# A change to a kernel

A Trainium2 kernel in Tile. Each change is traced through the code before it is run; then its result is given, and at the end why.

## The inputs

From the reference program:

~~~python
D_MODEL = 1024
BATCH = 1
SEQ = 512
DEPTH = 2
MLA_HEADS = 8
QK_NOPE_DIM = 64
QK_ROPE_DIM = 32
V_HEAD_DIM = 64
Q_LORA_RANK = 256
KV_LORA_RANK = 128
QK_HEAD_DIM = QK_NOPE_DIM + QK_ROPE_DIM
D_ATTN = MLA_HEADS * V_HEAD_DIM
ROPE_THETA = 10000.0
Q_BLOCK = 128
SSD_HEADS = 8
SSD_HEAD_DIM = 64
SSD_GROUPS = 2
SSD_STATE = 128
CONV_WIDTH = 4
CHUNK = 128
D_SSD = SSD_HEADS * SSD_HEAD_DIM
D_CONV = D_SSD + 2 * SSD_GROUPS * SSD_STATE
D_MIX = D_ATTN + D_SSD
D_IN = Q_LORA_RANK + KV_LORA_RANK + QK_ROPE_DIM + D_SSD + D_CONV + SSD_HEADS
D_FF = ((-(-8 * D_MODEL // 3) + 255) // 256) * 256
N_MOD = 6
EPS = 1e-6
kernel_name = "hymba_mla_ssd_adaln_block"
~~~

The reference program's inputs, by name, type and shape:

~~~text
x: float32 [1, 512, 1024]
c: float32 [1, 1024]
positions: int32 [1, 512]
norm1_w: float32 [2, 1024]
norm2_w: float32 [2, 1024]
w_ada: float32 [2, 1024, 6144]
b_ada: float32 [2, 6144]
w_in: float32 [2, 1024, 1960]
q_a_norm_w: float32 [2, 256]
w_q_up: float32 [2, 256, 768]
kv_a_norm_w: float32 [2, 128]
w_kv_up: float32 [2, 128, 1024]
q_nope_norm_w: float32 [2, 64]
q_pe_norm_w: float32 [2, 32]
k_nope_norm_w: float32 [2, 64]
k_pe_norm_w: float32 [2, 32]
conv_w: float32 [2, 4, 1024]
conv_b: float32 [2, 1024]
dt_bias: float32 [2, 8]
a_log: float32 [2, 8]
d_skip: float32 [2, 8]
ssd_norm_w: float32 [2, 512]
w_out: float32 [2, 1024, 1024]
w_gate_up: float32 [2, 1024, 5632]
w_down: float32 [2, 2816, 1024]
~~~

## The kernel

This version passes the check below. Parts that the changes do not touch are left out, as marked.

~~~python
from contextlib import ExitStack, contextmanager, nullcontext
import numpy as np
import concourse.bass as bass
import concourse.tile as tile
from concourse import mybir
from concourse._compat import with_exitstack
F32 = mybir.dt.float32
F32R = mybir.dt.float32r
BF16 = mybir.dt.bfloat16
I32 = mybir.dt.int32
AF = mybir.ActivationFunctionType
ALU = mybir.AluOpType
AX = mybir.AxisListType
PSUM = bass.MemoryType.PSUM
DRAM = bass.MemoryType.DRAM
PLAN = {
    'AD': 0x40220,
    'AGH': 1,
    'N': (5, 1),
    'NZ': (1, 0),
    'AP': (41, 27),
    'AS2': 8210,
    'WW': 18,
    'GE': (2, 2),
    'GS': (13, 2),
    'ZM': (0x1f1, 0xd7),
    'AU': 0xdf3,
    'GX': (13, 30),
    'ZL': (3, 4),
    'SA': (33, 55),
    'CP': (0x10, 0x7a),
# ... lines 32 to 43 left out
    'ON': (17, 55),
    'LT': (31, 7),
    'AM': (1, 0),
    'SD': (46, 25),
    'RX': (24, 21),
    'MP': (1, 1),
    'AR': (0x1, 0x1),
    'XL': (144, 88),
    'DD': (44, 4),
    'GL': (105, 20),
    'SM': (16, 42),
    'RD': (27, 22),
    'BD': (22, 45),
# ... lines 57 to 71 left out
P = 128
S = 512
D = 1024
KT = D // P
L = 2
H = 8
NOPE = 64
ROPE = 32
QKD = NOPE + ROPE
QR = 256
KVR = 128
NCH = S // P
DFF = 2816
FT = DFF // P
EPS = 1e-6
SCALE = QKD ** -0.5
MASKV = -3.0e38
B_IN, B_UP, B_OUT, B_GU, B_DN = 0, 16, 19, 27, 71
NBLK = 93
NR = 424
# ... lines 92 to 96 left out
MAGIC = 12582912.0
TWO_PI = 6.283185307179586
def _two_pi_parts():
    parts, rest = [], TWO_PI
    for n in (9, 20, 31):
        q = float(np.round(rest * 2.0 ** n) / 2.0 ** n)
        parts.append(q)
        rest -= q
    rest += 2.4492935982947064e-16
    parts.append(float(np.float32(rest)))
    return parts
HP = 400
FULL = slice(0, S)
HALVES = (slice(0, S // 2), slice(S // 2, S))
class Tensor:
    def __init__(self, tc):
        self.tc, self.pinned, self.now = tc, False, 0.0
    def _put(self, ins, t):
        if self.pinned:
            self.tc.keep_in_program_order(ins)
            self.now += t
    def matmul(self, out, lhsT, rhs, **kw):
        n = rhs.free_size() / 2400
        if lhsT.free_size() == 64:
            n *= 0.63
        self._put(self.tc.nc.tensor.matmul(out, lhsT, rhs, **kw), 4 * n if rhs.dtype == F32 else n)
    def transpose(self, out, in_, eye):
        self._put(self.tc.nc.tensor.transpose(out, in_, eye), 0.116)
class Kept:
    def __init__(self, tc, eng):
        self.tc, self.eng, self.kept = tc, eng, False
    def __getattr__(self, name):
        f = getattr(self.eng, name)
        def call(*args, **kw):
            i = f(*args, **kw)
            if self.kept:
                self.tc.keep_in_program_order(i)
            return i
        return call
INF = float("inf")
class Stream:
    def __init__(self, steps):
        self.steps = steps
        self.step()
    def step(self):
        self.ready = next(self.steps, None)
def drive(te, streams, back):
    te.pinned = True
    while streams:
        for s in streams + [back]:
            if s.ready is not None and s.ready() <= te.now:
                s.step()
                break
        else:
            te.now = min(s.ready() for s in streams + [back] if s.ready is not None)
            assert te.now < INF
        streams = [s for s in streams if s.ready is not None]
    te.pinned = False
@with_exitstack
def trunk(ctx, tc, xin, cin, pos, eye, consts, small, wada, ws, out):
    nc = tc.nc
    ve, se, ge = Kept(tc, nc.vector), Kept(tc, nc.scalar), nc.gpsimd
    te = Tensor(tc)
    cp = ctx.enter_context(tc.tile_pool(name="cp", bufs=1))
    wp = ctx.enter_context(tc.tile_pool(name="wp", bufs=3))
    tp = ctx.enter_context(tc.tile_pool(name="tp", bufs=3))
    dp = ctx.enter_context(tc.tile_pool(name="dp", bufs=1, space=DRAM))
    pools = {}
    def T(name, shape=None, dt=F32, tag="t", pool=tp, **k):
        return pool.tile(shape or [P, S], dt, name=name, tag=tag, **k)
    def tiny(name, n, bufs=2):
        return tp.tile([P, n], F32, name=name, tag="y" + name.split("_")[0], bufs=bufs)
    def bank(tag, name):
        return pools[tag].tile([P, S], F32, name=name, tag=tag)
    @contextmanager
    def psum(name, **tags):
        with ExitStack() as st:
            for t, n in tags.items():
                pools[t] = st.enter_context(tc.tile_pool(name=f"{name}{t}", bufs=n, space=PSUM, reuse_waits="tile"))
            yield
    ki = cp.tile([P, P], F32, name="ki")
    kc = cp.tile([P, NK], F32, name="kc")
    ones = cp.tile([P, P], F32, name="ones")
    cb = cp.tile([P, D], F32, name="cb")
    posi = cp.tile([P, NCH], I32, name="posi")
    xT = cp.tile([P, KT, S], F32, name="xT")
    sm = [cp.tile([P, NSM], F32, name=f"sm{l}") for l in range(L)]
    ident = ki
    def xload(sl):
        for k in range(0, KT, 2):
            nc.sync.dma_start(xT[:, k:k + 2, sl], xin[:, k:k + 2, sl])
# ... lines 188 to 196 left out
    eps = cp.tile([P, 1], F32, name="eps")
    ve.memset(eps, EPS)
    idb = cp.tile([P, P], BF16, name="idb")
    mkb = cp.tile([P, 4, P], BF16, name="mkb")
    cs2 = cp.tile([P, NCH, 2, 16], F32, name="cs2")
    sn2 = cp.tile([P, NCH, 2, 16], F32, name="sn2")
    def exp_ln_tables():
        tc.keep_in_program_order(nc.scalar.preload_act_table_set("natural_log_exp_and_others"))
    ang, kh = (cp.tile([P, NCH * 16], F32, name=n) for n in ("ang", "kh"))
# ... lines 206 to 213 left out
        ve.tensor_scalar(kk, kk, MAGIC, None, op0=ALU.subtract)
        ve.tensor_scalar(kh, kk, MAGIC * 2048.0, MAGIC * 2048.0, op0=ALU.add, op1=ALU.subtract)
        ve.tensor_tensor(kl, kk, kh, op=ALU.subtract)
        cs = _two_pi_parts()
# ... lines 218 to 221 left out
        ve.tensor_scalar(kk, kk, MAGIC, None, op0=ALU.subtract)
# ... lines 223 to 228 left out
        ve.tensor_tensor(ang, ang, kl, op=ALU.add)
        ve.tensor_scalar(ang, ang, pi, -pi, op0=ALU.min, op1=ALU.max)
    def sines():
        v4 = lambda t: t.rearrange("p (c f) -> p c f", f=16)
        se.activation(sn2[:, :, 0, :], v4(kh), AF.Sin, scale=-1.0)
        se.activation(sn2[:, :, 1, :], v4(kh), AF.Sin)
        se.activation(cs2[:, :, 0, :], v4(ang), AF.Sin)
    def wsplit(raw, name, n, eng=None):
        hi = wp.tile([P, 8, P], F32R, name=f"hi{name}", tag="hi")
        lo = wp.tile([P, 8, P], F32R, name=f"lo{name}", tag="lo")
        se.copy(hi[:, :n], raw[:, :n])
        (eng or ve).tensor_tensor(lo[:, :n], raw[:, :n], hi[:, :n].bitcast(F32), op=ALU.subtract)
        return hi, lo
    def slab(raw, src, name, n, eng=None):
        r2, hi, lo = (t.rearrange("p a b -> p (a b)")[:, 0:n] for t in (
            raw, wp.tile([P, 8, P], F32R, name=f"hi{name}", tag="hi"), wp.tile([P, 8, P], F32R, name=f"lo{name}", tag="lo")))
        nc.sync.dma_start(r2, src[:, 0:n])
        se.copy(hi, r2)
        (eng or ve).tensor_tensor(lo, r2, hi.bitcast(F32), op=ALU.subtract)
        return hi, lo
    def wraw(name):
        return wp.tile([P, 8, P], F32, name=f"raw{name}", tag="raw", bufs=3)
    def wload(l, b, n=8, dst=None, eng=None, scale=None):
        raw = wraw(f"{l}_{b}")
        nc.sync.dma_start(raw[:, :n], ws[l, b].rearrange("p (k m) -> p k m", m=P)[:, :n])
        if scale is not None:
            hi, lo = dst or (wp.tile([P, 8, P], F32R, name=f"{t}{l}_{b}", tag=t) for t in ("hi", "lo"))
            se.activation(hi, raw[:, :n], AF.Identity, scale=scale)
            ve.scalar_tensor_tensor(lo, raw[:, :n], scale, hi.bitcast(F32), op0=ALU.mult, op1=ALU.subtract)
            return hi, lo
        return wsplit(raw, f"{l}_{b}", n, eng)
    def mm3(ps, whi, wlo, xhi, xlo, start, stop, **kw):
        te.matmul(ps, whi, xhi, start=start, stop=False, **kw)
        te.matmul(ps, whi, xlo, start=False, stop=False, **kw)
        te.matmul(ps, wlo, xhi, start=False, stop=stop, **kw)
    def mmrow(ps, h, w, k, c):
        cs = slice(c * P, c * P + P)
        te.matmul(ps[:, 0:NR], h[0][:, k, cs], w[0], start=k == 0, stop=False)
        te.matmul(ps[:, 0:NR], h[1][:, k, cs], w[0], start=False, stop=False)
        te.matmul(ps[:, 0:NR], h[0][:, k, cs], w[1], start=False, stop=k == KT - 1)
    mods = [cp.tile([P, 48], F32, name=f"mods{l}") for l in range(L)]
    gn = [cp.tile([P, 16], F32, name=f"gn{l}") for l in range(L)]
# ... lines 271 to 284 left out
    def ada_fin(l, a, b):
        m = mods[l][:, a:b]
        ve.tensor_tensor(m, m, sm[l][:, C_BADA + a:C_BADA + b], op=ALU.add)
        if a // 8 in (1, 4):
            o = a % 8 + (0 if a // 8 == 1 else 8)
            nw = sm[l][:, C_N1 + o:C_N1 + o + b - a]
            ve.scalar_tensor_tensor(gn[l][:, o:o + b - a], m, 1.0, nw, op0=ALU.add, op1=ALU.mult)
    ada_q = []
    def ada_some(n, pool=None, pin=None):
        for _ in range(n):
            if ada_q:
                l, t = ada_q.pop(0)
                raw = None
                if pool is not None:
                    raw = pool.tile([P, 8, P], F32, name=f"rawa{l}_{t}", tag="rawa", bufs=2)
                ada1(l, t, raw, pin)
                if t % 8 == 7:
                    ada_fin(l, t - 7, t + 1)
# ... lines 303 to 305 left out
        se.activation(y, x, AF.Ln, scale=scale, bias=eps)
        se.activation(y, y, AF.Exp, scale=-0.5)
# ... lines 308 to 314 left out
        ve.scalar_tensor_tensor(y if out is None else out, a, 1.5, y, op0=ALU.add, op1=ALU.mult)
    class Norm:
        def __init__(self, l, which):
            self.l, self.which, self.nm = l, which, f"{l}{which}"
            self.acc = cp.tile([P, S], F32, name=f"acc{self.nm}", tag="acc")
        def add(self, k, sl, eng=None, first=None, last=None):
            x = xT[:, k, sl]
            if first if first is not None else k == 0:
                se.activation(self.acc[:, sl], x, AF.Square)
                return
            n = sl.stop - sl.start
            sq = T(f"sq{self.nm}{k}_{sl.start}")[:, 0:n]
            se.activation(sq, x, AF.Square)
            last = last if last is not None else k == KT - 1
            (ve if last else eng or ge).tensor_tensor(self.acc[:, sl], self.acc[:, sl], sq, op=ALU.add)
        def scale(self, sl, ps=None, rb=None):
            n = sl.stop - sl.start
            nm = f"{self.nm}_{sl.start}"
            if ps is None:
                ps = bank("ms", f"nst{nm}")
                te.matmul(ps[:, 0:n], ones, self.acc[:, sl], start=True, stop=True)
                rb = ps[:, n:2 * n]
            a = T(f"na{nm}")
            rsqrt(a[:, n:2 * n], ps[:, 0:n], 1.0 / D, nm, a[:, 0:n], rb)
            return rb
        def hidden(self, h, sl):
            self.apply(h, self.scale(sl), sl)
        def apply(self, h, rb, sl, ks=range(KT)):
            for k in ks:
                hid(self.l, self.which, h, k, rb, sl)
    def hid(l, which, h, k, rb, sl=slice(0, S), eng=None):
        o = 0 if which == 1 else 8
        so = (0 if which == 1 else 24) + k
        sh = mods[l][:, so:so + 1]
        hh, hl = h
        t = T(f"ht{l}{which}{k}_{sl.start}")
        n = sl.stop - sl.start
        ve.scalar_tensor_tensor(t[:, :n], xT[:, k, sl], gn[l][:, o + k:o + k + 1], rb[:, :n], op0=ALU.mult, op1=ALU.mult)
        se.activation(hh[:, k, sl], t[:, :n], AF.Identity, bias=sh)
        if eng is not None:
            u = T(f"hu{l}{which}{k}_{sl.start}")[:, :n]
            se.activation(u, t[:, :n], AF.Identity, bias=sh)
            return eng.tensor_tensor(hl[:, k, sl], u, hh[:, k, sl].bitcast(F32), op=ALU.subtract)
        return ve.scalar_tensor_tensor(hl[:, k, sl], t[:, :n], sh, hh[:, k, sl].bitcast(F32), op0=ALU.add, op1=ALU.subtract)
    hid_hl = (cp.tile([P, KT, S], F32R, name="hh"), cp.tile([P, KT, S], F32R, name="hl"))
    def split(hi, lo, src, eng=None):
        se.copy(hi, src)
        (eng or ve).tensor_tensor(lo, src, hi.bitcast(F32), op=ALU.subtract)
    def mtile(l, b, h, name, eng=None):
        hi, lo = wload(l, b, eng=eng)
        ps = bank("mm", name)
        for k in range(KT):
            mm3(ps, hi[:, k, :], lo[:, k, :], h[0][:, k, :], h[1][:, k, :], k == 0, k == KT - 1)
        return ps
    def mtiles_halves(l, bs, h, names):
        ws_ = [wload(l, b) for b in bs]
        pss = [bank("mm", n) for i, n in enumerate(names)]
        for sl in HALVES:
            for k in range(KT):
                for (hi, lo), ps in zip(ws_, pss):
                    mm3(ps[:, sl], hi[:, k, :], lo[:, k, :], h[0][:, k, sl], h[1][:, k, sl], k == 0, k == KT - 1)
        return pss
    def mixer(l, h, rows, first):
        s_ = sm[l]
        with tc.tile_pool(name=f"mx{l}", bufs=1) as mp:
            xbc = mp.tile([P, 8, S], F32, name=f"xbc{l}")
            qT = mp.tile([P, H, S], F32, name=f"qT{l}")
            kT = mp.tile([P, H, S], F32, name=f"kT{l}")
            v = mp.tile([P, NCH, S], F32, name=f"v{l}")
            mix = hid_hl
            nfirst = PLAN['N'][l]
            nz = PLAN['NZ'][l]
            zA = mp.tile([P, nz, S], F32, name=f"zA{l}") if nz else None
            zs = {8 + i: zA[:, i, :] for i in range(nz)}
            dtr = mp.tile([P, NCH, H], F32, name=f"dtr{l}")
            ard = dp.tile([4, 8 * P], F32, name=f"ard{l}", tag="ard")
            dt, acs, eacs, dec, cd = (mp.tile([P, 32], F32, name=f"{n}{l}") for n in ("dt", "acs", "eacs", "dec", "cd"))
            def decays():
                c8 = lambda t: t.rearrange("p (c h) -> p c h", h=H)
                tt = T(f"steps{l}")
                u, e_, w_, d_, z_, adt = (tt[:, 32 * i:32 * i + 32] for i in range(6))
                arT = tt[0:32, 192:192 + P]
                ve.tensor_tensor(c8(u), dtr, s_[:, C_DTB:C_DTB + H].unsqueeze(1).broadcast_to([P, NCH, H]), op=ALU.add)
                ve.scalar_tensor_tensor(e_, u, -1.0, u, op0=ALU.mult, op1=ALU.min)
                se.activation(e_, e_, AF.Exp)
                ve.tensor_scalar(w_, e_, 1.0, None, op0=ALU.add)
                ve.tensor_scalar(d_, w_, 1.0, None, op0=ALU.subtract)
                se.activation(w_, w_, AF.Ln)
                ve.tensor_scalar(z_, d_, 0.0, None, op0=ALU.is_equal)
                ve.tensor_tensor(d_, d_, z_, op=ALU.add)
                ve.tensor_tensor(w_, w_, z_, op=ALU.add)
                ve.reciprocal(d_, d_)
                ve.tensor_tensor(w_, w_, d_, op=ALU.mult)
                ve.tensor_tensor(w_, w_, e_, op=ALU.mult)
                ve.scalar_tensor_tensor(dt, u, 0.0, w_, op0=ALU.max, op1=ALU.add)
                se.activation(z_[:, 0:H], s_[:, C_AL:C_AL + H], AF.Exp)
                ve.scalar_tensor_tensor(c8(adt), c8(dt), -1.0, z_[:, 0:H].unsqueeze(1).broadcast_to([P, NCH, H]),
                                        op0=ALU.mult, op1=ALU.mult)
                yield after(0, PLAN['AP'][l])
                aps = bank("ms", f"aps{l}")
                te.matmul(aps[:, 0:32], tri, adt, start=True, stop=True)
                te.matmul(aps[:, 32:64], ones, adt, start=True, stop=True)
                te.matmul(aps[0:32, 64:64 + P], adt, tri, start=True, stop=True)
                ve.tensor_copy(acs, aps[:, 0:32])
                ve.tensor_tensor(dec, aps[:, 32:64], acs, op=ALU.subtract)
                ve.tensor_copy(arT, aps[0:32, 64:64 + P])
                se.activation(cd, aps[:, 32:64], AF.Exp)
                se.activation(dec, dec, AF.Exp)
                se.activation(eacs, acs, AF.Exp)
                nc.sync.dma_start(ard.rearrange("c (h s) -> (c h) s", h=8), arT)
            def after(t, d=0):
                t = (t or te.now) + d
                return lambda: t
            got = {"act": 0, "x": None, "z": None, "edge": True}
            nrm, kept = Norm(l, 2), {}
            def dense():
                tiles = [(t, B_IN + 4 + t) for t in range(nfirst, 12)]
                w = {}
                def load(i):
                    if i < len(tiles) and i not in w:
                        w[i] = wload(l, tiles[i][1], eng=ge if PLAN['ZM'][l] & 1 << tiles[i][0] else None)
                for i, (t, b) in enumerate(tiles):
                    got["edge"] = True
                    yield after(0) if t < 8 + nz else (lambda: 0 if "v" in got else INF)
                    got["edge"] = False
# ... lines 440 to 451 left out
                    else:
                        z = zs[t]
                        se.copy(z, ps)
                        e = T(f"ze{l}{t}")
                        se.activation(e, ps, AF.Exp, scale=-1.0)
                        se.activation(e, e, AF.Ln, bias=1.0)
                        se.activation(e, e, AF.Exp, scale=-1.0)
                        ge.tensor_tensor(z, z, e, op=ALU.mult)
                    if t == 7:
                        got["x"] = te.now + PLAN['GX'][l] / 10
                got["z"] = te.now + PLAN['ZL'][l]
                got["edge"] = True
                yield lambda: max(got.get((n, c), INF) for n in ("am", "sm") for c in range(2))
                for _ in out_proj(l, mix, nrm, HALVES[0], kept):
                    yield after(0)
            def silu(t):
                tc.keep_in_program_order(se.activation(t, t, AF.Silu))
                got["act"] = te.now + PLAN['SA'][l]/10 + t.free_size() / 1200
            def conv(t, ps):
                a = xbc[:, t, :]
                cw = lambda j: s_[:, C_CW + 4 * t + j:C_CW + 4 * t + j + 1]
                se.activation(a, ps, AF.Identity, bias=s_[:, C_CB + t:C_CB + t + 1], scale=cw(3))
                for j in (2, 1, 0):
                    d = 3 - j
                    if j == 2 and PLAN['CP'][l] & 1 << t:
                        y = T(f"cv{l}{t}")
                        se.activation(y, ps, AF.Identity, scale=cw(j))
                        ge.tensor_tensor(a[:, d:], a[:, d:], y[:, :S - d], op=ALU.add)
                        continue
                    ve.scalar_tensor_tensor(a[:, d:], ps[:, :S - d], cw(j), a[:, d:], op0=ALU.mult, op1=ALU.add)
            with tc.tile_pool(name=f"up{l}", bufs=2) as up, psum(f"u{l}", mm=2, ms=2, at=4):
                def one(name, shape, dt=F32):
                    return up.tile(shape, dt, name=f"{name}{l}", tag=name, bufs=1)
                rws = [up.tile([P, 2, NR], F32, name=f"rw{l}{i}", tag="row", bufs=3) for i in range(2)]
                lv, ly = one("lv", [P, 12]), one("ly", [P, 12])
                for c, ps in enumerate(rows()):
                    rw = rws[c // 2][:, c % 2, :]
                    (ve.tensor_copy if PLAN['RW'][l] & 1 << c else se.copy)(rw, ps[:, 0:NR])
                    jk = up.tile([P, S], F32, name=f"jl{l}{c}", tag="lsq", bufs=PLAN['LQ'])
# ... lines 491 to 494 left out
                for c in range(NCH):
# ... lines 496 to 499 left out
                    hi, lo = one(f"lh{c}", [P, 3 * P], F32R), one(f"ll{c}", [P, 3 * P], F32R)
                    split(hi, lo, tps[:, 0:3 * P])
                    lat.append((hi, lo))
                ksq = T(f"ksq{l}", [P, NCH, 32])
# ... lines 504 to 522 left out
                def rope(x, cw, sw, shape, name, re=ve):
                    a = T(f"rp{name}", [P] + shape)
                    cwb, swb = cw.broadcast_to([P] + shape), sw.broadcast_to([P] + shape)
                    re.tensor_tensor(a[:, :, 0:16], x[:, :, 16:32], swb[:, :, 0:16], op=ALU.mult)
                    re.tensor_tensor(a[:, :, 16:32], x[:, :, 0:16], swb[:, :, 16:32], op=ALU.mult)
                    re.tensor_tensor(x, x, cwb, op=ALU.mult)
                    re.tensor_tensor(x, x, a, op=ALU.add)
# ... lines 530 to 534 left out
                def up3(ps, c, i, w, gs, start, stop):
                    hi, lo = (t[:, i * P:i * P + P] for t in lat[c])
                    te.matmul(ps, hi, w[0][:, gs], start=start, stop=False)
                    te.matmul(ps, lo, w[0][:, gs], start=False, stop=False)
                    te.matmul(ps, hi, w[1][:, gs], start=False, stop=stop)
                def heads(src, dst, col, cs, nm):
                    for g in range(2):
                        tq = bank("ms", f"t{nm}{g}")
                        for j in range(4):
                            te.transpose(tq[0:QKD, j * P:j * P + P], src[:, 4 * g + j, :], ident)
                        d = dst[0:QKD, 4 * g:4 * g + 4, cs]
                        t4 = tq[0:QKD, :].rearrange("p (a b) -> p a b", b=P)
                        se.activation(d, t4, AF.Identity, scale=s_[0:QKD, col:col + 1])
                def kv_up(c):
                    cs = slice(c * P, c * P + P)
                    kr = up.tile([P, 2 * NR], F32, name=f"kr{l}{c}", tag="row", bufs=3)
# ... lines 551 to 567 left out
                def q_up(c):
                    cs = slice(c * P, c * P + P)
                    qr = up.tile([P, 2 * NR], F32, name=f"qr{l}{c}", tag="row", bufs=3)
# ... lines 571 to 623 left out
            with tc.tile_pool(name=f"s2{l}", bufs=2) as sp, psum(f"v{l}", ms=2, sc=2, pt=1, op=1, mm=2):
                zB = sp.tile([P, 4 - nz, S], F32, name=f"zB{l}", tag="zB", bufs=1)
                zs.update({8 + nz + i: zB[:, i, :] for i in range(4 - nz)})
                def bc(t, c):
                    return t[:, 8 * c:8 * c + 8].unsqueeze(2).broadcast_to([P, 8, 64])
                def v8(t):
                    return t.rearrange("p (h d) -> p h d", d=64)
                def chunk(c):
                    return slice(c * P, c * P + P)
# ... lines 633 to 635 left out
                def scores(c, h0, g):
# ... lines 637 to 641 left out
                    if c == 0:
                        te.matmul(sc, idb, mkb.rearrange("p a b -> p (a b)"), start=True, stop=True)
                    for e in range(g):
                        te.matmul(scv[:, e, :], qT[0:QKD, h0 + e, chunk(c)], kT[0:QKD, h0 + e, 0:n],
                                  start=c > 0, stop=c == 0, skip_group_check=c == 0)
                        if c > 0:
                            te.matmul(scv[:, e, n - P:n], idb, mkb[:, 0, :], start=False, stop=True)
                    nm = T(f"nm{l}{c}{h0}", [P, 4], tag="nm", bufs=4)
                    ve.tensor_reduce(nm[:, 0:g], scv, axis=AX.X, op=ALU.max, negate=True)
                    p = sp.tile([P, S], F32, name=f"p{l}{c}{h0}", tag="p", bufs=3)
                    for e in range(g):
                        se.activation(p[:, e * n:e * n + n], scv[:, e, :], AF.Exp, bias=nm[:, e:e + 1],
                                      accum_out=sums[c][:, h0 + e:h0 + e + 1])
                    probs[c, h0] = p
                def turn(c, h0, g):
                    p, m = probs[c, h0], g * (c + 1) * P
                    pt = bank("pt", f"pt{l}{c}{h0}")
                    for kb in range(m // P):
                        te.transpose(pt[:, kb * P:kb * P + P], p[:, kb * P:kb * P + P], ident)
                    pT = sp.tile([P, S], F32, name=f"pT{l}{c}{h0}", tag="pT", bufs=3)
                    (ve.tensor_copy if PLAN['PT'][l] & 1 << items.index((c, h0, g)) else se.copy)(pT[:, :m], pt[:, :m])
                    probs[c, h0] = pT
                def values(c, h0, g):
# ... lines 665 to 667 left out
                    for hp in range(h0 - h0 % 2, h0 + g, 2):
                        for kb in range(c + 1):
                            for hh in (hp, hp + 1):
                                pT, o = (probs[c, hh], 0) if g == 1 else (probs[c, h0], (hh - h0) * n)
                                te.matmul(ops[c][64 * (hh % 2):64 * (hh % 2) + 64, hp * 64:hp * 64 + P],
                                          v[:, kb, hh * 64:hh * 64 + 64], pT[:, o + kb * P:o + kb * P + P],
                                          start=kb == 0, stop=kb == c)
                    if h0 + g == H:
# ... lines 676 to 701 left out
                def norms():
                    for what, c in (("r", 0), ("r", 1), ("m", 0), ("r", 2), ("m", 1), ("r", 3), ("m", 2), ("m", 3)):
                        if what == "r":
# ... lines 705 to 708 left out
                            se.copy(wide.rearrange("p a (j d) -> p a j d", d=64),
                                    rs.rearrange("p (a j) -> p a j", j=2).unsqueeze(3).broadcast_to([P, 4, 2, 64]))
                            yield after(0, PLAN['RX'][l] / 10)
                            ps = bank("ms", f"rp{l}{c}")
                            for t in range(4):
                                te.transpose(ps[:, t * P:t * P + P], qT[:, t, chunk(c)], ident)
                            se.copy(r, ps.rearrange("p (a b) -> p a b", b=P))
                            got["r", c] = te.now
                        else:
                            yield lambda: got.get(("on", c), INF) if got["z"] else INF
                            split(mix[0][:, 0:4, chunk(c)], mix[1][:, 0:4, chunk(c)], on[c], ge if PLAN['MP'][l] else ve)
                            got["am", c] = te.now + PLAN['AM'][l] / 10
                ar, xdt, br, ys, state = {}, {}, {}, {}, {}
                def ssd_decay(c):
                    a = ar[c] = sp.tile([P, 8, P], F32, name=f"ar{l}{c}", tag="ar", bufs=1)
                    nc.sync.dma_start(a.rearrange("p h s -> p (h s)"), ard[c:c + 1, :].partition_broadcast(P))
                def ssd_decay2(c):
                    a = ar[c]
                    if c > 0:
                        for j in range(2):
                            pp = slice(64 * j, 64 * j + 64)
                            se.activation(xbc[pp, 4:8, chunk(c - 1)], a[pp, j:8:2, :], AF.Exp)
                    for hh in range(H):
                        ve.tensor_scalar(a[:, hh, :], a[:, hh, :], acs[:, 8 * c + hh:8 * c + hh + 1], 0.0,
                                         op0=ALU.subtract, op1=ALU.min)
                    se.activation(a, a, AF.Exp)
                def ssd_rows(c):
                    ps = bank("ms", f"xr{l}{c}")
                    for t in range(4):
                        te.transpose(ps[:, t * P:t * P + P], xbc[:, t, chunk(c)], ident)
                    xdt[c] = sp.tile([P, S], F32, name=f"xdt{l}{c}", tag="xdt", bufs=1)
                    ve.tensor_tensor(v8(xdt[c]), v8(ps), bc(dt, c), op=ALU.mult)
                def ssd_cb(c):
                    cs = chunk(c)
                    ps = bank("ms", f"cbp{l}{c}")
                    for g in range(2):
                        te.matmul(ps[:, g * P:g * P + P], xbc[:, 4 + g, cs], xbc[:, 6 + g, cs], start=True, stop=True)
                    if c < NCH - 1:
                        for g in range(2):
                            te.transpose(ps[:, 256 + g * P:256 + g * P + P], xbc[:, 4 + g, cs], ident)
                        br[c] = sp.tile([P, 256], F32, name=f"br{l}{c}", tag="br", bufs=1)
                    cbm = sp.tile([P, 2, P], F32, name=f"cbm{l}{c}", tag="cbm", bufs=1)
                    ve.tensor_tensor(cbm, ps[:, 0:256].rearrange("p (g s) -> p g s", g=2),
                                     tri.unsqueeze(1).broadcast_to([P, 2, P]), op=ALU.mult)
                    for g in range(2):
                        (ge if PLAN['AR'][l] & 1 << g else ve).tensor_tensor(ar[c][:, 4 * g:4 * g + 4], ar[c][:, 4 * g:4 * g + 4],
                                                        cbm[:, g:g + 1].broadcast_to([P, 4, P]), op=ALU.mult)
                    if c < NCH - 1:
                        se.copy(br[c], ps[:, 256:512])
                def ssd_diag(c):
                    ps = bank("ms", f"yps{l}{c}")
                    for hh in range(H):
                        te.matmul(ps[64 * (hh % 2):64 * (hh % 2) + 64, hh // 2 * P:hh // 2 * P + P],
                                  xdt[c][:, hh * 64:hh * 64 + 64], ar[c][:, hh, :], start=True, stop=True)
                    y = ys[c] = sp.tile([P, 4, P], F32, name=f"y{l}{c}", tag="y")
                    for t in range(4):
                        ve.scalar_tensor_tensor(y[:, t, :], xbc[:, t, chunk(c)], s_[:, C_DSK + t:C_DSK + t + 1],
                                                ps[:, t * P:t * P + P], op0=ALU.mult, op1=ALU.add)
                def ssd_carry(c):
                    ps = bank("ms", f"yo{l}{c}")
                    for t in range(4):
                        te.matmul(ps[:, t * P:t * P + P], state[c][:, t * P:t * P + P], xbc[:, 6 + t // 2, chunk(c)],
                                  start=True, stop=True)
                    y2 = T(f"y2{l}{c}", [P, 4, P])
                    ve.tensor_tensor(y2, ps.rearrange("p (a b) -> p a b", b=P), xbc[:, 4:8, chunk(c - 1)], op=ALU.mult)
                    ge.tensor_tensor(ys[c], ys[c], y2, op=ALU.add)
                def ssd_state(c):
                    xdd = sp.tile([P, S], F32, name=f"xdd{l}{c}", tag="xdd", bufs=1)
                    ge.tensor_tensor(v8(xdd), v8(xdt[c]), bc(dec, c), op=ALU.mult)
                    ps = bank("ms", f"sps{l}{c}")
                    for g in range(2):
                        te.matmul(ps[:, 256 * g:256 * g + 256], br[c][:, g * P:g * P + P],
                                  xdd[:, 256 * g:256 * g + 256], start=True, stop=True)
                    st = state[c + 1] = sp.tile([P, S], F32, name=f"st{l}{c}", tag="st")
                    if c == 0:
                        ve.tensor_copy(st, ps)
                    else:
                        ge.tensor_tensor(v8(st), v8(state[c]), bc(cd, c), op=ALU.mult)
                        ve.tensor_tensor(st, st, ps, op=ALU.add)
                def gate(c):
                    y, cs = ys[c], chunk(c)
                    for i, (z, a, b) in enumerate(((zA, 0, nz), (zB, nz, 4))):
                        if b > a:
                            (ge if PLAN['GE'][l] & 1 << i else ve).tensor_tensor(y[:, a:b], y[:, a:b], z[:, :, cs], op=ALU.mult)
                    se.activation(xbc[:, 0:4, cs], y, AF.Square)
                    sq = xbc[:, 0:4, cs].rearrange("p (g u) s -> p u g s", u=2)
                    (ge if PLAN['GS'][l] & 1 << c else ve).tensor_tensor(sq[:, 0], sq[:, 0], sq[:, 1], op=ALU.add)
                def finish(c):
                    y, cs = ys[c], chunk(c)
                    ps = bank("ms", f"gn{l}{c}")
                    sq = xbc[:, 0:4, cs].rearrange("p (g u) s -> p u g s", u=2)
                    te.matmul(ps[:, 0:256], ones, sq[:, 0], start=True, stop=True)
                    r, w = T(f"gr{l}{c}"), T(f"gw{l}{c}", [P, 4, P])
                    rsqrt(r[:, 256:512], ps[:, 0:256], 1.0 / 256, f"g{l}{c}", r[:, 0:256])
                    for t in range(4):
                        ve.scalar_tensor_tensor(w[:, t, :], y[:, t, :], s_[:, C_SNW + t:C_SNW + t + 1],
                                                r[:, 256 + t // 2 * P:256 + t // 2 * P + P], op0=ALU.mult, op1=ALU.mult)
                    split(mix[0][:, 4:8, cs], mix[1][:, 4:8, cs], w, ge)
                def states():
                    yield lambda: INF if got["x"] is None else got["x"]
                    silu(xbc)
                    exp_ln_tables()
                    yield after(0, PLAN['XL'][l] / 10)
                    d = te.now + PLAN['DD'][l] / 10
                    ssd_decay(0)
                    ssd_decay2(0)
                    for c in range(NCH):
                        ssd_rows(c)
                        r = te.now
                        if c > 0:
                            yield lambda: INF if got["z"] is None else max(got["z"], y)
                            gate(c - 1)
                            y = te.now + PLAN['GL'][l]/10
                        yield after(d)
                        ssd_cb(c)
                        b = te.now
                        if c > 0:
                            yield after(y)
                            finish(c - 1)
                            got["sm", c - 1] = te.now + PLAN['SM'][l] / 10
                        yield after(max(r + PLAN['RD'][l] / 10, b + PLAN['BD'][l] / 10))
                        ssd_diag(c)
                        y = te.now + PLAN['YD'][l] / 10
                        if c < NCH - 1:
                            d = te.now + PLAN['DD'][l] / 10
                            ssd_decay(c + 1)
                        if c > 0:
                            yield after(st)
                            ssd_carry(c)
                            y = te.now + PLAN['YC'][l] / 10
                        if c < NCH - 1:
                            ssd_decay2(c + 1)
                            yield after(r + PLAN['RS'][l] / 10)
                            ssd_state(c)
                            st = te.now + PLAN['ST'][l] / 10
                            yield after(0)
                    c = NCH - 1
                    yield after(y)
                    gate(c)
                    yield after(te.now, PLAN['GL'][l]/10)
                    finish(c)
                got["v"] = True
                pace = PLAN['PACE'][l] / 100
                sts = [Stream(states()), Stream(norms()), Stream(attention())]
                drive(te, [sts[int(i)] for i in f"{PLAN['OR'][l]:03}"], back)
                while back.ready is not None:
                    back.step()
        return mix, nrm, {m: kept[m] for m in list(kept)[-3:]}
    def out_proj(l, mix, nrm, sl, kept):
        n = sl.stop - sl.start
        old = list(kept)
        for i, m in enumerate(old + [m for m in range(KT) if m not in old]):
            if m not in kept:
                kept[m] = wload(l, B_OUT + m, eng=ge if (PLAN['OB'][l] if sl.start else PLAN['OA'][l]) & 1 << i else None)
            hi, lo = kept[m]
            nm = f"ops{l}{m}_{sl.start}"
# ... lines 865 to 867 left out
            for k in range(KT):
                mm3(ps, hi[:, k, :], lo[:, k, :], mix[0][:, k, sl], mix[1][:, k, sl], k == 0, k == KT - 1)
                if k < KT - 1:
                    yield
# ... lines 872 to 875 left out
    def ffn(l, h):
        with tc.tile_pool(name=f"ff{l}", bufs=1) as fp:
            ah = fp.tile([P, FT, S], F32R, name=f"ah{l}")
            al = fp.tile([P, FT, S], F32R, name=f"al{l}")
# ... lines 880 to 883 left out
            def gu(i):
                return pre[i] if i < nh else mtile(l, B_GU + i, h, f"gup{l}{i}", ge if PLAN['FW'][l] & 1 << i % 4 else None)
            for f in range(FT):
                sg = T(f"sg{l}{f}")
# ... lines 888 to 898 left out
            def blk(n):
                if n // 8 not in cur:
                    cur[n // 8] = wload(l, B_DN + n // 8, eng=ge if PLAN['FD'][l] & 1 << n // 8 % 4 else None)
                hi, lo = cur[n // 8]
                return hi[:, n % 8, :], lo[:, n % 8, :]
            nrm = Norm(l + 1, 1) if l + 1 < L else None
            def down(ps, m, sl, ks):
                for k in ks:
                    hi, lo = blk(m * FT + k)
                    mm3(ps, hi, lo, ah[:, k, sl], al[:, k, sl], k == 0, k == FT - 1)
            def add(ps, m, sl):
                x = xT[:, m, sl]
                ve.scalar_tensor_tensor(x, ps, mods[l][:, 40 + m:41 + m], x, op0=ALU.mult, op1=ALU.add)
                if nrm is None:
                    nc.sync.dma_start(out[:, m, sl], x)
# ... lines 914 to 941 left out
    for l in range(L):
        if l == 0:
            with tc.tile_pool(name="s0", bufs=6) as s0, psum("s", ms=1, st=NCH + NC0):
                sps = [bank("st", f"st{i}") for i in range(NCH + NC0)]
                nst = bank("ms", "nst0")
                def warm(n):
                    for _ in range(n):
                        te.matmul(sps[-1][:, 0:P], ones, ones, start=True, stop=True)
                nrm = Norm(0, 1)
                rs0 = s0.tile([P, S], F32, name="rs0", bufs=1)
                h = hid_hl
                wk0 = ws[0, 0:7].rearrange("b p m -> (b p m)").rearrange("(k p m) -> k p m", p=P, m=7 * P)
                def squares(sl):
                    sq = s0.tile([P, KT, S // 2], F32, name=f"sq01{sl.start}", tag="sq", bufs=2)
                    for k in range(0, KT, 2):
                        x = xT[:, k:k + 2, sl]
                        if sl.start and k > 2:
                            ve.tensor_tensor(sq[:, k:k + 2], x, x, op=ALU.mult)
                        else:
                            se.activation(sq[:, k:k + 2], x, AF.Square)
                    return sq
                def stat(sl, sq):
                    for k in range(KT):
                        te.matmul((nst if sl.start else sps[-2])[:, 0:S // 2], ones, sq[:, k], start=k == 0, stop=k == KT - 1)
                def scale(sl):
                    nrm.scale(sl, nst if sl.start else sps[-2], rs0[:, sl])
                nw1 = sm[0][:, C_N1:C_N1 + 8]
                gb = s0.tile([P, 8], F32, name="gb", bufs=1)
                def load(k):
                    for t in (8 + k, k):
                        ada1(0, t, s0.tile([P, 8, P], F32, name=f"raws{t}", tag="raws"))
                        m = mods[0][:, t:t + 1]
                        if t < 8:
                            ve.tensor_tensor(m, m, sm[0][:, C_BADA + t:C_BADA + t + 1], op=ALU.add)
                        else:
                            ve.scalar_tensor_tensor(gn[0][:, k:k + 1], m, nw1[:, k:k + 1], gb[:, k:k + 1], op0=ALU.mult, op1=ALU.add)
                    return slab(wraw(f"k{k}"), wk0[k], f"k{k}", NS0)
                def mms(k, w, sl):
                    hi, lo = w
                    for c in range(sl.start // P, sl.stop // P):
                        mmrow(sps[c], h, (hi[:, 0:NR], lo[:, 0:NR]), k, c)
                    for i in range(NC0):
                        cs = slice(NR + i * P, NR + i * P + P)
                        mm3(sps[NCH + i][:, sl], hi[:, cs], lo[:, cs], h[0][:, k, sl], h[1][:, k, sl],
                            k == 0 and sl.start == 0, k == KT - 1, skip_group_check=True)
# ... lines 987 to 1017 left out
            def rows():
                return sps[:NCH]
            def first(t):
                return sps[NCH + t] if t < NC0 else mtile(0, B_IN + 4 + t, h, f"wps0{t}", eng=ge)
        else:
            def rows():
                pss = [bank("at", f"rps{l}{c}") for c in range(NCH)]
                sl = [slab(wraw(f"r{l}{j}"), ws[l, j], f"r{l}{j}", 2 * NR, ge) for j in range(3)]
                def run(j, cs):
                    for i in range(2):
                        for c in cs:
                            mmrow(pss[c], h, [t[:, i * NR:i * NR + NR] for t in sl[j]], 2 * j + i, c)
# ... lines 1030 to 1037 left out
            def first(t):
                return mtile(l, B_IN + 4 + t, h, f"wps{l}{t}", eng=ge)
        mix, nrm, kept = mixer(l, h, rows, first)
# ... lines 1041 to 1068 left out
    def cols(v):
        return v.reshape(-1, P).T
# ... lines 1071 to 1097 left out
        def mt(w):
            k, m = w.shape
            return w.reshape(k // P, P, m // P, P).transpose(2, 1, 0, 3)
# ... lines 1101 to 1123 left out
def kernel(**inputs):
# ... lines 1125 to 1128 left out
    for name, a in _pack(inputs):
        arrays[name] = a
        args.append(nc.dram_tensor(name, a.shape, mybir.dt.from_np(a.dtype), kind="ExternalInput").ap())
    args.append(nc.dram_tensor("out", (P, KT, S), F32, kind="ExternalOutput").ap())
# ... lines 1133 to 1138 left out
~~~

## The check

Each version is built for the chip and then run in the instruction-level simulator with its race detector on. The run must end, and the outputs must be finite and agree with the reference within bounds. A version can fail by a data race, a semaphore race, a deadlock, NaN or inf, wrong values, a read of memory that it has not written, or a refusal by the build. The simulator fills memory that was never written with NaN and refuses most reads of bytes that still belong to an earlier tile. Tile gives a tile its slot at its first write; tiles of one tag take their slots in the order in which the code first writes them, while other ready work may be reordered; a deadlock over slots is found when the kernel is built.

## Change 1, to the kernel above

~~~diff
--- before.py
+++ after.py
@@ -14,15 +14,13 @@
 PSUM = bass.MemoryType.PSUM
 DRAM = bass.MemoryType.DRAM
 PLAN = {
-    'AD': 0x40220,
+    'AD': 0,
     'AGH': 1,
     'N': (5, 1),
     'NZ': (1, 0),
     'AP': (41, 27),
     'AS2': 8210,
     'WW': 18,
-    'GE': (2, 2),
-    'GS': (13, 2),
     'ZM': (0x1f1, 0xd7),
     'AU': 0xdf3,
     'GX': (13, 30),
@@ -47,7 +45,6 @@
     'SD': (46, 25),
     'RX': (24, 21),
     'MP': (1, 1),
-    'AR': (0x1, 0x1),
     'XL': (144, 88),
     'DD': (44, 4),
     'GL': (105, 20),
@@ -388,7 +385,7 @@
             zs = {8 + i: zA[:, i, :] for i in range(nz)}
             dtr = mp.tile([P, NCH, H], F32, name=f"dtr{l}")
             ard = dp.tile([4, 8 * P], F32, name=f"ard{l}", tag="ard")
-            dt, acs, eacs, dec, cd = (mp.tile([P, 32], F32, name=f"{n}{l}") for n in ("dt", "acs", "eacs", "dec", "cd"))
+            dt, acs, nacs, dec, dtd, cd = (mp.tile([P, 32], F32, name=f"{n}{l}") for n in ("dt", "acs", "nacs", "dec", "dtd", "cd"))
             def decays():
                 c8 = lambda t: t.rearrange("p (c h) -> p c h", h=H)
                 tt = T(f"steps{l}")
@@ -416,11 +413,12 @@
                 te.matmul(aps[:, 32:64], ones, adt, start=True, stop=True)
                 te.matmul(aps[0:32, 64:64 + P], adt, tri, start=True, stop=True)
                 ve.tensor_copy(acs, aps[:, 0:32])
+                ve.tensor_scalar(nacs, acs, -1.0, None, op0=ALU.mult)
                 ve.tensor_tensor(dec, aps[:, 32:64], acs, op=ALU.subtract)
                 ve.tensor_copy(arT, aps[0:32, 64:64 + P])
                 se.activation(cd, aps[:, 32:64], AF.Exp)
                 se.activation(dec, dec, AF.Exp)
-                se.activation(eacs, acs, AF.Exp)
+                ve.tensor_tensor(dtd, dt, dec, op=ALU.mult)
                 nc.sync.dma_start(ard.rearrange("c (h s) -> (c h) s", h=8), arT)
             def after(t, d=0):
                 t = (t or te.now) + d
@@ -718,7 +716,7 @@
                             yield lambda: got.get(("on", c), INF) if got["z"] else INF
                             split(mix[0][:, 0:4, chunk(c)], mix[1][:, 0:4, chunk(c)], on[c], ge if PLAN['MP'][l] else ve)
                             got["am", c] = te.now + PLAN['AM'][l] / 10
-                ar, xdt, br, ys, state = {}, {}, {}, {}, {}
+                ar, xdt, xdd, br, ys, state = {}, {}, {}, {}, {}, {}
                 def ssd_decay(c):
                     a = ar[c] = sp.tile([P, 8, P], F32, name=f"ar{l}{c}", tag="ar", bufs=1)
                     nc.sync.dma_start(a.rearrange("p h s -> p (h s)"), ard[c:c + 1, :].partition_broadcast(P))
@@ -729,15 +727,16 @@
                             pp = slice(64 * j, 64 * j + 64)
                             se.activation(xbc[pp, 4:8, chunk(c - 1)], a[pp, j:8:2, :], AF.Exp)
                     for hh in range(H):
-                        ve.tensor_scalar(a[:, hh, :], a[:, hh, :], acs[:, 8 * c + hh:8 * c + hh + 1], 0.0,
-                                         op0=ALU.subtract, op1=ALU.min)
-                    se.activation(a, a, AF.Exp)
+                        se.activation(a[:, hh, :], a[:, hh, :], AF.Exp, bias=nacs[:, 8 * c + hh:8 * c + hh + 1])
                 def ssd_rows(c):
                     ps = bank("ms", f"xr{l}{c}")
                     for t in range(4):
                         te.transpose(ps[:, t * P:t * P + P], xbc[:, t, chunk(c)], ident)
                     xdt[c] = sp.tile([P, S], F32, name=f"xdt{l}{c}", tag="xdt", bufs=1)
                     ve.tensor_tensor(v8(xdt[c]), v8(ps), bc(dt, c), op=ALU.mult)
+                    if c < NCH - 1:
+                        xdd[c] = sp.tile([P, S], F32, name=f"xdd{l}{c}", tag="xdd", bufs=1)
+                        ve.tensor_tensor(v8(xdd[c]), v8(ps), bc(dtd, c), op=ALU.mult)
                 def ssd_cb(c):
                     cs = chunk(c)
                     ps = bank("ms", f"cbp{l}{c}")
@@ -751,8 +750,8 @@
                     ve.tensor_tensor(cbm, ps[:, 0:256].rearrange("p (g s) -> p g s", g=2),
                                      tri.unsqueeze(1).broadcast_to([P, 2, P]), op=ALU.mult)
                     for g in range(2):
-                        (ge if PLAN['AR'][l] & 1 << g else ve).tensor_tensor(ar[c][:, 4 * g:4 * g + 4], ar[c][:, 4 * g:4 * g + 4],
-                                                        cbm[:, g:g + 1].broadcast_to([P, 4, P]), op=ALU.mult)
+                        ve.scalar_tensor_tensor(ar[c][:, 4 * g:4 * g + 4], ar[c][:, 4 * g:4 * g + 4], 1.0,
+                                                cbm[:, g:g + 1].broadcast_to([P, 4, P]), op0=ALU.min, op1=ALU.mult)
                     if c < NCH - 1:
                         se.copy(br[c], ps[:, 256:512])
                 def ssd_diag(c):
@@ -771,28 +770,26 @@
                                   start=True, stop=True)
                     y2 = T(f"y2{l}{c}", [P, 4, P])
                     ve.tensor_tensor(y2, ps.rearrange("p (a b) -> p a b", b=P), xbc[:, 4:8, chunk(c - 1)], op=ALU.mult)
-                    ge.tensor_tensor(ys[c], ys[c], y2, op=ALU.add)
+                    ve.tensor_tensor(ys[c], ys[c], y2, op=ALU.add)
                 def ssd_state(c):
-                    xdd = sp.tile([P, S], F32, name=f"xdd{l}{c}", tag="xdd", bufs=1)
-                    ge.tensor_tensor(v8(xdd), v8(xdt[c]), bc(dec, c), op=ALU.mult)
                     ps = bank("ms", f"sps{l}{c}")
                     for g in range(2):
                         te.matmul(ps[:, 256 * g:256 * g + 256], br[c][:, g * P:g * P + P],
-                                  xdd[:, 256 * g:256 * g + 256], start=True, stop=True)
+                                  xdd[c][:, 256 * g:256 * g + 256], start=True, stop=True)
                     st = state[c + 1] = sp.tile([P, S], F32, name=f"st{l}{c}", tag="st")
                     if c == 0:
                         ve.tensor_copy(st, ps)
                     else:
-                        ge.tensor_tensor(v8(st), v8(state[c]), bc(cd, c), op=ALU.mult)
+                        ve.tensor_tensor(v8(st), v8(state[c]), bc(cd, c), op=ALU.mult)
                         ve.tensor_tensor(st, st, ps, op=ALU.add)
                 def gate(c):
                     y, cs = ys[c], chunk(c)
                     for i, (z, a, b) in enumerate(((zA, 0, nz), (zB, nz, 4))):
                         if b > a:
-                            (ge if PLAN['GE'][l] & 1 << i else ve).tensor_tensor(y[:, a:b], y[:, a:b], z[:, :, cs], op=ALU.mult)
+                            ve.tensor_tensor(y[:, a:b], y[:, a:b], z[:, :, cs], op=ALU.mult)
                     se.activation(xbc[:, 0:4, cs], y, AF.Square)
                     sq = xbc[:, 0:4, cs].rearrange("p (g u) s -> p u g s", u=2)
-                    (ge if PLAN['GS'][l] & 1 << c else ve).tensor_tensor(sq[:, 0], sq[:, 0], sq[:, 1], op=ALU.add)
+                    ve.tensor_tensor(sq[:, 0], sq[:, 0], sq[:, 1], op=ALU.add)
                 def finish(c):
                     y, cs = ys[c], chunk(c)
                     ps = bank("ms", f"gn{l}{c}")
@@ -803,7 +800,7 @@
                     for t in range(4):
                         ve.scalar_tensor_tensor(w[:, t, :], y[:, t, :], s_[:, C_SNW + t:C_SNW + t + 1],
                                                 r[:, 256 + t // 2 * P:256 + t // 2 * P + P], op0=ALU.mult, op1=ALU.mult)
-                    split(mix[0][:, 4:8, cs], mix[1][:, 4:8, cs], w, ge)
+                    split(mix[0][:, 4:8, cs], mix[1][:, 4:8, cs], w)
                 def states():
                     yield lambda: INF if got["x"] is None else got["x"]
                     silu(xbc)
~~~

### Trace

1. The hunks in order.
- `PLAN`: `'AD'` goes from 0x40220 to 0; `'GE'`, `'GS'` and `'AR'` are removed.
- `mixer`: `eacs` is dropped; `nacs` and `dtd` are new [128, 32] fp32 tiles in `mp`.
- `decays`: `nacs = -acs` and `dtd = dt * dec` on VectorE; the `eacs` exponential is removed.
- New dict `xdd`.
- `ssd_decay2`: eight clamped subtractions and one Exp become eight Exp activations with `bias=nacs[...]`, unclamped.
- `ssd_rows`: `xdd[c]` (tag "xdd", bufs=1) is written from the "ms" bank, for c < 3.
- `ssd_cb`: the mask product becomes `min(ar, 1.0) * cbm` on VectorE.
- `ssd_carry`, `ssd_state`, `gate`, `finish`: GpSimd work moves to VectorE; `ssd_state` reads `xdd[c]`.

2. Are removed names still read? `'GE'`, `'GS'` and `'AR'` appear in the printed code only on lines the diff rewrites. `eacs` is written in `decays` and no printed line reads it. The reader of `PLAN['AD']` is in left-out lines, as are parts of `dense` and `ada1`; nothing is concluded about them.

3. Who writes `nacs` and `dtd` before the first read? `nacs` follows `ve.tensor_copy(acs, aps[:, 0:32])`; its reader is ordered by Tile on the tile dependency. `ve.tensor_tensor(dtd, dt, dec, op=ALU.mult)` is traced after `se.activation(dec, dec, AF.Exp)`, so it takes the exponentiated `dec`. All 32 columns of both are written. `nacs` is read where `acs` was read and `dtd` where `dt` is read, both written in the same generator after the single `yield`, as `acs` and `ard` are. `ssd_decay2(0)` needs that part traced and precedes `ssd_rows(0)`, so `dtd` exists by then.

4. Is `xdd` the same value? Before: (ps·dt)·dec. After: ps·(dt·dec). Only rounding differs. One tensor input is in PSUM (`ps`) and `bc(dtd, c)` is in SBUF, which respects the one-PSUM-input rule.

5. Can the single "xdd" slot deadlock? Order in `states`: trip 0 runs `ssd_rows(0)` (write xdd[0]) and ends in `ssd_state(0)` (two matmuls read it). Trip 1 writes xdd[1] after those matmuls are traced and reads it in `ssd_state(1)`. Trip 2 is the same. Trip 3 skips both under `c < NCH - 1`. Each write waits only on earlier-traced readers, and the write inputs are the transposes of its own `ssd_rows`. The "xr" bank is held for one more VectorE instruction whose slot is already releasable. No cycle forms. Space: the same 2048 bytes per partition for the tag, and `mp` grows by one tile of 128 bytes.

6. What does `a` hold in `ssd_decay2`? `adt = -dt * exp(A)` is never positive. `te.matmul(aps[:, 0:32], tri, adt)` gives acs[m, (c h)] = sum over k of tri[k, m]·adt[k, (c h)], the running sum within a chunk of 128 positions. `te.matmul(aps[0:32, 64:64 + P], adt, tri)` gives the same sums transposed, which go through `ard` and are broadcast: a[p, hh, s] = acs[s, 8c + hh]. The old code formed min(acs[s] − acs[p], 0) and then the exponential, always in [0, 1]. The new code forms exp(acs[s] + nacs[p]) = exp(acs[s] − acs[p]) with no clamp. For s ≥ p the argument is at most 0 and the results agree. For s < p the argument is the sum of |adt| over positions s+1 to p, positive, and largest at p = 127, s = 0.

7. Does that exponential overflow? fp32 ends near 3.4e38, so exp overflows above about 88.7. Across 127 steps that needs a mean |adt| of 88.7/127 ≈ 0.70 in one head of one chunk. There are 8 heads × 4 chunks × 2 layers = 64 such sums. `dt` is softplus of `dtr + dt_bias`, built from `e_`, `w_` and the final `max`/`add`; the factor is exp of the column `C_AL`. The drawn values of that parameter and of the bias are not printed, so the sum cannot be formed exactly. Sample cases: u near 0 gives dt ≈ 0.69, and a factor slightly above 1 already gives 127 × 0.69 ≈ 88. With dt = 0.1 a factor of 7 suffices; with dt = 0.05 a factor of 14. `dtr` is a projection of the normalised hidden state, and softplus is convex, so spread in `dtr` raises the mean of dt. Only if every head has a slow decay do all 64 sums stay under 88.7. Overflow to +inf in the lower corner of `ar[c]` is likely from `ssd_decay2(0)` on.

8. Does the later clamp absorb it? `ve.scalar_tensor_tensor(ar, ar, 1.0, cbm, op0=ALU.min, op1=ALU.mult)` computes min(inf, 1.0) = 1.0, then multiplies by `cbm`, which `tri` has zeroed for s < p: 1.0 × 0 = 0. The order min-then-mult avoids inf × 0, and min(exp(x), 1) equals exp(min(x, 0)). Between the two instructions nothing else reads `ar[c]`: the `xbc[pp, 4:8, chunk(c - 1)]` exponential reads `a` before the in-place loop, with arguments at most 0, and `ssd_diag` comes after `ssd_cb`. So final outputs would be right. But the inf is written into `ar[c]` by ScalarE and read by VectorE as an operand, which is an inf on the way under the check's wording. The Trainium skill, "ScalarE activation tables: per-element evaluation and per-set limits", states that large arguments select a saturation cubic; what that cubic returns for exp the Trainium skill does not say. The arithmetic value is beyond fp32.

9. Are the new operands legal? The Trainium skill, "ScalarE: Activation LUTs", states that bias may be a per-partition [128, 1] operand, applied before the function; `nacs[:, 8c+hh]` fits, columns 0 to 31. Exp is in the preloaded table set. The `scalar_tensor_tensor` has in0 `ar[c][:, 4g:4g+4]` of [128, 4, 128] and in1 `cbm[:, g:g+1]` broadcast to the same shape; both start at partition 0, so no quadrant mismatch arises. The moved operations in `ssd_carry`, `ssd_state`, `gate` and `split` have SBUF operands starting at partition 0, and `split` with `eng=None` resolves to `ve` by `(eng or ve)`. The removed GpSimd instructions carried no hand-written waits; Tile regenerates dependencies, including VectorE to VectorE, as for `st` scaled and then added.

10. Weighing. Names, slots, banks and operand rules close in steps 2 to 5 and 9. The one open fault is the unclamped exponential of steps 6 to 8: independent of schedule, dependent on the drawn decay rates. If any of the 64 sums exceeds 88.7, an inf appears in `ar[c]` before the `min` removes it. A pass remains possible, closed by `op0=ALU.min` with 1.0, if the rates are small or the intermediate inf is tolerated. The forecast is an inf on the way, first in `ssd_decay2`.

Verdict before the run: it produces NaN or inf (chance of passing: 40 in 100).

### Result

The version produced NaN or inf.

~~~text
NonfiniteError: dt.float32@ar12_7051_set+640:[[1024, 128], [1, 128]]_acted has 14 nonfinite elements, 0.08544921875%
~~~

## Trying a fix

Steps 6 and 7 found this fault. `ar12_7051` is layer 1, chunk 2; offset 640 in rows of 1024 is head 5, and 14 of its 16384 exponentials are nonfinite. The repair must bound the argument before `AF.Exp`: min(`a`, `acs`) does so and keeps the biased activations.

~~~diff
--- before.py
+++ after.py
@@ -727,4 +727,5 @@
                             pp = slice(64 * j, 64 * j + 64)
                             se.activation(xbc[pp, 4:8, chunk(c - 1)], a[pp, j:8:2, :], AF.Exp)
+                    ve.tensor_tensor(a, a, acs[:, 8 * c:8 * c + 8].unsqueeze(2).broadcast_to([P, 8, P]), op=ALU.min)
                     for hh in range(H):
                         se.activation(a[:, hh, :], a[:, hh, :], AF.Exp, bias=nacs[:, 8 * c + hh:8 * c + hh + 1])
~~~

With min(`a`, `acs`) + `nacs`, every argument is at most 0, as under the old clamp, so each exponential stays in [0, 1]. The new instruction has two SBUF inputs of shape [128, 8, 128] from partition 0, takes no tile or bank, and follows the `xbc` exponential that needs `a` unclamped. The remaining risk is a second fault in left-out lines, such as the reader of `'AD'`, or one hidden after layer 1, chunk 2; layer 0 already ran through the same code. Chance of passing: 90 in 100.

The patched version passed the check.

The pass confirms that bounding the argument before `AF.Exp` is enough, and that no second fault in this check lay behind it; the patched version was not run on a chip. The patch cures the overflow. It gives up a little of the change: one VectorE instruction per chunk returns, and all eight exponentials wait for it. The clamp at 1.0 in `ssd_cb` is now redundant, and a plain product could replace it there.

## Why change 1 failed

The deciding rule comes from the message and the check: a nonfinite result of a ScalarE activation (`_acted`) is refused where it arises, so the later `op0=ALU.min` with 1.0 does not excuse it. Before the change, `op0=ALU.subtract, op1=ALU.min` against 0.0 bounded the argument first.

On a chip (not run), an inf or any large value would become 1.0 by the later min and meet the zeros of `cbm`, so likely only the checker objects.

The trace in hindsight. Steps 6 and 7 found the unclamped exponential. Step 8 followed the inf to the later min that removes it, and still counted it as a failure under the check's wording. Step 7 called overflow likely "from `ssd_decay2(0)` on"; the report came only in layer 1, chunk 2. Step 7 rested on a guess about unprinted decay rates, step 3 on the left-out drive of `decays`, step 6 on the unprinted `tri`. The result settles both doubts of step 10: at least one sum passes the limit, and the intermediate inf is refused.

To carry over. When a change moves a clamp from before an Exp to after it, compute the largest argument over the whole tile, masked entries included, against the fp32 limit of about 88.7. The check refuses the inf where the Exp activation produces it, even if a later min would remove it.
